# A change to a kernel

A Trainium2 kernel in raw Bass. Each change is traced through the code before it is run; then its result is given, and at the end why.

## The inputs

From the reference program:

~~~python
D_MODEL = 1024
BATCH = 1
SEQ = 512
DEPTH = 1
POOL_WIDTH = D_MODEL // 2
POOL_WINDOWS = (2, 4, 8, 16)
N_POOL_GROUPS = len(POOL_WINDOWS)
POOL_GROUP = POOL_WIDTH // N_POOL_GROUPS
HEAD_DIM = 64
N_HEADS = (D_MODEL // 2) // HEAD_DIM
N_KV = 2
HEADS_PER_KV = N_HEADS // N_KV
Q_WIDTH = N_HEADS * HEAD_DIM
KV_WIDTH = N_KV * HEAD_DIM
CMP_STRIDE = 16
CMP_BLOCK = 2 * CMP_STRIDE
CMP_HIDDEN = 4 * HEAD_DIM
SLC_BLOCK = 64
N_SELECT = 16
WINDOW = 512
Q_BLOCK = SLC_BLOCK
ALIBI_MAX = 8.0
MIX_SIZES = (POOL_WIDTH, Q_WIDTH, KV_WIDTH, KV_WIDTH, KV_WIDTH, KV_WIDTH, KV_WIDTH, KV_WIDTH, 3 * N_HEADS, 2 * D_MODEL)
MIX_IN = sum(MIX_SIZES)
V_SLOTS = (3, 5, 7)
D_FF = 2816
ALPHA = (2.0 * DEPTH) ** 0.25
BETA = (8.0 * DEPTH) ** -0.25
LN_EPS = 1e-5
NEG = -1e30
FORCE = 1e9
kernel_name = 'hybrid_pool_nsa_macaron_block'
~~~

The reference program's inputs, by name, type and shape:

~~~text
x: float32 [1, 512, 1024]
c: float32 [1, 1024]
ln_in_g: float32 [1024]
ln_in_b: float32 [1024]
w_ada: float32 [1, 1024, 9216]
b_ada: float32 [1, 9216]
ffn1_w_in: float32 [1, 1024, 5632]
ffn1_w_out: float32 [1, 2816, 1024]
ln1_g: float32 [1, 1024]
ln1_b: float32 [1, 1024]
w_mix_in: float32 [1, 1024, 3864]
pool_w: float32 [1, 4, 128, 128]
pool_scale: float32 [1, 512]
cmp_pos_k: float32 [1, 32, 64]
cmp_k_w1: float32 [1, 2048, 256]
cmp_k_w2: float32 [1, 256, 64]
cmp_pos_v: float32 [1, 32, 64]
cmp_v_w1: float32 [1, 2048, 256]
cmp_v_w2: float32 [1, 256, 64]
w_branch_a: float32 [1, 512, 1024]
w_branch_b: float32 [1, 512, 1024]
w_mix_out: float32 [1, 1024, 1024]
ln2_g: float32 [1, 1024]
ln2_b: float32 [1, 1024]
ffn2_w_in: float32 [1, 1024, 5632]
ffn2_w_out: float32 [1, 2816, 1024]
ln3_g: float32 [1, 1024]
ln3_b: float32 [1, 1024]
~~~

## The kernel

This version passes the check below. Parts that the changes do not touch are left out, as marked.

~~~python
import math
from contextlib import ExitStack
import numpy as np
import concourse.bass as bass
from concourse import mybir
F32 = mybir.dt.float32
F32R = mybir.dt.float32r
ALU = mybir.AluOpType
ACT = mybir.ActivationFunctionType
AX = mybir.AxisListType
P = 128
D = 1024
T = 512
KT = D // P
TT = T // P
F = 2816
FT = F // P
# ... lines 18 to 31 left out
IN_PANELS = 2 * FT
# ... lines 33 to 43 left out
assert B_MIX % 4 == 0 and B_FFN2 % 4 == 0
C_BADA, C_LNG, C_LNB, C_PSCALE, C_C = 0, 72, 104, 136, 140
N_COLS = 148
# ... lines 47 to 58 left out
GROUP = 4
# ... lines 60 to 80 left out
O_X = SBUF_BASE
# ... lines 82 to 85 left out
O_WLO = O_WHI + 4 * 4096
O_ADARAW = O_WLO + 4 * 4096
O_ACC = O_ADARAW + 3 * 2048
O_SCR = O_ACC + 3 * 4096
O_REGION = O_SCR + 4 * 2048
O_CONST = O_REGION + 2 * FT * 4 * T
# ... lines 92 to 97 left out
def part(h):
    return slice(HALF * h, HALF * h + HALF)
# ... lines 100 to 103 left out
def need(eng, sem, value):
    if not isinstance(value, int) or value > 0:
        eng.wait_ge(sem, value)
def build(nc, xT, cols, ada_w, ada1, ffn_in, ffn_out, mix_w, pool_w, branch_w, mixout_w,
          w1, w2, pos, ident_in, dist_in, cbias_in, cmask_in, icnt_in, out):
    with ExitStack() as ctx:
        def at(name, shape, offset, dt=F32):
            return nc.alloc_sbuf_tensor_at(name, shape, dt, offset=offset)
        ctx.enter_context(nc.sbuf_tensor("whole", [P, 53200], F32))
        X = at("X", [P, KT, T], O_X)
# ... lines 114 to 118 left out
        ada_raw = at("ada_raw", [P, 3, 512], O_ADARAW)
        acc = at("acc", [P, 3, 1024], O_ACC)
        scr = at("scr", [P, 4, T], O_SCR)
        hh = at("hh", [P, KT, T], O_ADARAW)
        hbuf = at("hbuf", [P, KT, T], O_REGION + 20480)
        act_hi = at("act_hi", [P, FT, T], O_REGION, F32R)
        act_lo = at("act_lo", [P, FT, T], O_REGION + FT * 2048, F32R)
# ... lines 126 to 139 left out
        PT = at("PT", [P, 2, 2, PT_LEN], O_ADARAW)
# ... lines 141 to 164 left out
        ident = at("ident", [P, P], o)
        ones = at("ones", [P, P], o + 512)
        VC = at("VC", [P, P], o + 1024)
        colv = at("colv", [P, N_COLS], o + 1536)
        ada = at("ada", [P, 72], o + 2144)
        mod = at("mod", [P, 6, 8], o + 2432)
        cact = at("cact", [P, 8], o + 2624)
        posv = at("posv", [P, 2, PAIRS], o + 2688)
        w2s = at("w2s", [P, 2, HID_T, HEAD], o + 2816)
        icnt = at("icnt", [P, 4, 16], o + 3840)
        kcB = at("kcB", [P, 2 * N_CMP], o + 4096)
# ... lines 176 to 182 stand in the diff
        def sem(name):
            return ctx.enter_context(nc.semaphore(name))
        raw_landed = [sem(f"raw_landed{i}") for i in range(2)]
        ada_landed = [sem(f"ada_landed{i}") for i in range(3)]
        ada0_landed = [sem(f"ada0_landed{i}") for i in range(KT)]
        x_landed = [sem(f"x_landed{i}") for i in range(4)]
        ident_landed = sem("ident_landed")
        const_landed = sem("const_landed")
        cols_landed = sem("cols_landed")
        mixc_landed = sem("mixc_landed")
        out_stored = sem("out_stored")
        split_hi = sem("split_hi")
        split_done = sem("split_done")
        panels_used = sem("panels_used")
        memset_done = sem("memset_done")
        c_tanh = sem("c_tanh")
        ada_used = sem("ada_used")
# ... lines 200 to 205 stand in the diff
        q_added = sem("q_added")
        sq_done = sem("sq_done")
        x_squared = sem("x_squared")
        h0_made = sem("h0_made")
        h0_hi = sem("h0_hi")
        stats_ready = sem("stats_ready")
        stats_small = sem("stats_small")
        rows_ready = sem("rows_ready")
        rows_copied = sem("rows_copied")
        pick_made = sem("pick_made")
        cpad_made = sem("cpad_made")
# ... lines 217 to 301 left out
        ADA_BASE = {1: 0, "mix": 48, 2: 96}
        N_ADA = {1: 6, "mix": 6, 2: 2}
        ADA_CHUNK = {1: 2, "mix": 5, 2: 8}
        ADA_SLOT = {1: [0, 0, 0], "mix": [16, 16, 16], 2: [32, 32, 32]}
        def ada_slot_count(phase, step, q):
            per = 2 if N_ADA[phase] == 6 else 1
# ... lines 308 to 310 left out
        def chunk_base(n):
            return 0 if n == 1 else FT
        @block.sync
        def _(sp):
            def panel(p, src, width=1024, slot=None):
                need(sp, split_done, p - 1)
                sp.dma_start(raw[:, slot, 0:width], src).then_inc(raw_landed[slot], 16)
            def ada_unit(phase, step, q):
                u = ADA_BASE[phase] + N_ADA[phase] * step + q
                need(sp, ada_used, u - (2 if N_ADA[phase] == 6 else 1))
# ... lines 321 to 323 left out
            def feed_forward(n):
                base = in_base(n)
                def step(it, with_ada, with_panels=True):
                    for j in range(4):
                        c = 2 * it + 2 + j // 2
                        if with_panels:
                            panel(base + 4 * it + 4 + j, ffn_in[n - 1, c, j % 2, :, :], slot=j % 2)
                        if with_ada:
                            per = N_ADA[n]
                            for q in ([0, 1], [2], [3, 4], [5])[j]:
                                if q < per:
                                    ada_unit(n, it, q)
                if n == 2:
                    for p in range(GROUP):
                        need(sp, split_done, base + p - 1)
# ... lines 339 to 347 left out
                    for p in range(GROUP, 6):
                        need(sp, split_done, base + p - 1)
# ... lines 350 to 360 left out
                with sp.Fori(1, KT) as it:
                    step(it, True)
                with sp.Fori(KT, FT // 2 - 1) as it:
                    step(it, False)
                ob = base + IN_PANELS
                with sp.Fori(0, 2) as it:
                    for m4 in range(4):
                        off = 0
                        for j, kn in enumerate(OUT_SPLIT):
                            i = 3 * m4 + j
                            panel(ob + 12 * it + i,
                                  ffn_out[n - 1, 4 * it + m4, :, off * P:(off + kn) * P],
                                  width=kn * P, slot=i % 2)
                            off += kn
            for i in range(4):
                sp.dma_start(X[:, 2 * i:2 * i + 2, :], xT[:, 2 * i:2 * i + 2, :]).then_inc(
# ... lines 377 to 387 left out
            for i, name in enumerate(MIX):
# ... lines 389 to 391 left out
                elif i < GROUP:
                    need(sp, split_done, p - 1)
                    for k in range(2 * i, 2 * i + 2):
                        at_ = GROUP * (k % 2) * P
                        sp.dma_start(raw[:, p % 2, at_:at_ + GROUP * P].rearrange("p (m c) -> p m c", c=P),
# ... lines 397 to 410 left out
            for i in range(3 * KT):
                if i >= 3:
                    branch_panel(i + 2)
                for q in range(2 * (i % 3), 2 * (i % 3) + 2):
                    ada_unit("mix", i // 3, q)
# ... lines 416 to 419 left out
            for m in range(KT):
# ... lines 421 to 424 left out
                sp.dma_start(out[m, :, :], X[:, m, :]).then_inc(out_stored, 16)
            sp.wait_ge(out_stored, 16 * KT)
        @block.gpsimd
        def _(gp):
# ... lines 429 to 436 left out
            def splits(start, end):
# ... lines 438 to 444 left out
                with gp.Fori(head, tail) as it:
                    for slot in range(4):
                        split(4 * it + slot, slot)
# ... lines 448 to 495 left out
        @block.tensor
        def _(pe):
            def product(o_, wslot, kk, xh, xl, first, last):
                ws = slice(kk * P, (kk + 1) * P)
                pe.matmul(o_, w_hi[:, wslot, ws], xh, start=first, stop=False)
                pe.matmul(o_, w_hi[:, wslot, ws], xl, start=False, stop=False)
                return pe.matmul(o_, w_lo[:, wslot, ws], xh, start=False, stop=last)
            def panel_over_h(p, wslot, b, h_wait=None):
                pe.wait_ge(split_done, p + 1)
                for k in range(KT):
                    if h_wait is not None:
# ... lines 507 to 518 stand in the diff
                if k == 0:
                    pe.wait_ge(cpad_made, 1)
                if k >= 2:
                    pe.wait_ge(first_mod, k - 1)
                for r in range(KT):
                    q = r % 4
                    ins = pe.matmul(psum[32 * q:32 * q + 32, b, 0:2 * P], cpad[:, r, :],
                                    ada_first[k][:, r, :], start=(r < 4), stop=(r >= 4))
                ins.then_inc(first_rows, 1)
            def first_modulation_cols(k):
                b = 6 + k % 2
                pe.wait_ge(first_rows_taken, k + 1)
# ... lines 531 to 534 left out
            def first_norm():
                for m in range(KT):
# ... lines 537 to 539 left out
                    pe.matmul(psum[q:q + 32, 0, :], ones[:, 0:32], X[:, m, :], start=(m < 2), stop=(m >= 6))
# ... lines 541 to 551 left out
            def first_norm_row(i):
                pe.wait_ge(stats_small, i + 1)
                for t in range(TT):
                    ins = pe.matmul(psum[:, 2 + i, t * P:(t + 1) * P], st[:, (0, 5)[i], t:t + 1].broadcast_to([P, P]),
                                    ident[:, :], start=True, stop=True)
                ins.then_inc(rows_ready, 1)
            def last_norm():
# ... lines 559 to 563 left out
                def turn(t, tiles):
                    for m in tiles:
                        ins = pe.transpose(psum[:, 2 * t + m // 4, (m % 4) * P:(m % 4) * P + P],
                                           X[:, m, t * P:(t + 1) * P], ident[:, :])
# ... lines 568 to 571 left out
                columns(7, 0, X[:, KT - 1, :]).then_inc(last_columns, 1)
# ... lines 573 to 580 left out
                for m in range(KT):
# ... lines 582 to 585 left out
                    for t in range(TT):
                        ins = pe.transpose(psum[:, 2 * (m % 4) + half, t * P:(t + 1) * P],
                                           tokens[:, t, m * P:(m + 1) * P], ident[:, :])
                    ins.then_inc(turned_back, 1)
            def turned_sums(L, h):
                late = len(LATE[L])
                for i, added in enumerate((sum_half, q_half)):
                    pe.wait_ge(added, ZH0[L] + late * (h + 1))
                    for t in range(2):
                        to = HALF * i + P * t
                        ins = pe.transpose(psum[:, SUM_BANK, to:to + P], scr[:, i, HALF * h + P * t:HALF * h + P * t + P],
                                           ident[:, :])
                ins.then_inc(stats_ready, 1)
            def rows(L, h):
                pe.wait_ge(stats_small, 2 * L + h + 1)
                for i in range(2):
                    for t in range(2):
                        to = HALF * i + P * t
                        ins = pe.transpose(psum[:, ROW_BANK[L][h], to:to + P],
                                           st[:, (7, 6)[i], 2 * h + t:2 * h + t + 1].broadcast_to([P, P]), ident[:, :])
# ... lines 606 to 629 left out
            def feed_forward(n):
                base, cb = in_base(n), chunk_base(n)
                def chunk(it, c2, b, taken=None):
                    c = 2 * it + c2
                    need(pe, hidden_made, cb + c - 1 if taken is None else taken)
                    for gu in range(2):
                        panel_over_h(base + 2 * c + gu, 2 * c2 + gu, b + gu)
                if n == 1:
# ... lines 638 to 652 left out
                    chunk(1, 1, 6, 0)
                    chunk(2, 0, 0, cb + 1)
                    chunk(2, 1, 2, cb + 2)
                else:
# ... lines 657 to 659 left out
                        if k % 4 == 0:
                            pe.wait_ge(split_done, base + GROUP + k // 4 + 1)
                        for gu in range(2):
                            ins = product(bank(gu), k // 4, 2 * (k % 4) + gu, h_hi[:, k, :], h_lo[:, k, :],
                                          k == 0, k == KT - 1)
                        if k % 4 == 3:
                            ins.then_inc(panels_used, 1)
                    chunk(1, 1, 6, 0)
                    chunk(2, 0, 0, cb + 3)
                    chunk(2, 1, 2, cb + 2)
                with pe.Fori(3, FT // 2) as it:
# ... lines 671 to 684 stand in the diff
                        for j, kn in enumerate(OUT_SPLIT):
                            i = 3 * m4 + j
                            pe.wait_ge(split_done, ob + 12 * it + i + 1)
                            if it == 0 and m4 == 0:
                                pe.wait_ge(act_split, cb + k + kn)
                            for kk in range(kn):
                                ins = product(bank(4 + m4 % 2), i % 4, kk, act_hi[:, k, :],
                                              act_lo[:, k, :], k == 0, k == FT - 1)
                                k += 1
# ... lines 694 to 700 stand in the diff
                        k = 0
                        for j, kn in enumerate(OUT_SPLIT):
                            if h == 0:
                                pe.wait_ge(split_done, ob + 21 + j + 1)
                            for kk in range(kn):
                                ins = product(psum[:, 5 - h, part(h)], 1 + j, kk, act_hi[:, k, part(h)],
                                              act_lo[:, k, part(h)], k == 0, k == FT - 1)
                                if h == 1 and kk == kn - 1:
                                    ins.then_inc(panels_used, 1)
                                elif k == FT - 1:
                                    ins.then_inc(half_made, 1)
# ... lines 712 to 722 left out
            pe.wait_ge(ident_landed, 16)
# ... lines 724 to 757 left out
            for t in range(TT):
                ins = pe.transpose(psum[:, 4, P * t:P * t + P], vT[:, 0, t * P:(t + 1) * P], ident[:, :])
# ... lines 760 to 763 left out
            for kt in range(HID_T):
                ins = pe.transpose(psum[:, 3, P * kt:P * kt + P], scr[:, 0, P * kt:P * kt + P], ident[:, :])
# ... lines 766 to 790 left out
            def score(u, t):
# ... lines 792 to 810 left out
                for hd in range(2):
                    rows = slice(64 * hd, 64 * hd + 64)
# ... lines 813 to 830 left out
            for g in range(GROUPS):
                pe.wait_ge(act_evac, MIX8.index("vslc") - 1 + g)
                for t in range(TT):
                    ins = pe.transpose(psum[:, 2 + g, P * t:P * t + P], vT[:, g, t * P:(t + 1) * P], ident[:, :])
                ins.then_inc(v_turned, 1)
                pe.wait_ge(poolout_split, g + 1)
                for t in range(TT):
                    ins = pe.transpose(psum[:, 4 + g, P * t:P * t + P],
                                       Pc[:, t, HPG * g:HPG * g + HPG, :].rearrange("p h n -> p (h n)"),
                                       ident[:, :])
                ins.then_inc(cmp_PT, 1)
            def turn(u, i):
# ... lines 843 to 856 left out
                for hd in heads:
                    for kt in range(t + 1):
                        ins = pe.transpose(psum[:, TURN_BANK[i % 3], col:col + P],
                                           Pr[:, u % 2, hd, P_OFF[t] + kt * P:P_OFF[t] + (kt + 1) * P], ident[:, :])
                        col += P
                ins.then_inc(turned, 1)
            def weigh(u):
                j, br = PAIR_UNITS[u]
                r = 32 * j
                halves = (slice(0, 64), slice(64, 128))
# ... lines 867 to 905 left out
            for m in range(KT):
# ... lines 907 to 913 left out
                    panel_over_h(p, p % 4, b)
                panel_over_h(p + 1, (p + 1) % 4, b + 1)
                p += 2
                if m == 0:
                    weigh(NPU - 1)
                pe.wait_ge(split_done, p + 1)
                for k in range(4):
                    product(bank(b + 2), p % 4, k, pool_hi[:, k, :], pool_lo[:, k, :], k == 0, k == 3)
                if m == 0:
                    pe.wait_ge(o_split, HPG)
                for k in range(4):
# ... lines 925 to 935 stand in the diff
                for k in range(KT):
                    if m == 0:
                        pe.wait_ge(br_split, k + 1)
# ... lines 939 to 945 stand in the diff
                    if h == 0 and i < 2:
                        pe.wait_ge(z_done, Z0[2] + m - 1)
                    else:
                        pe.wait_ge(sum_half, ZH0[2] + 3 * h + i - 1)
                    if h == 0:
                        pe.wait_ge(split_done, p + 1)
                    for k in range(KT):
                        ins = product(psum[:, (m + h) % 2, part(h)], p % 4, k, mixed_hi[:, k, part(h)],
                                      mixed_lo[:, k, part(h)], k == 0, k == KT - 1)
                        if k == KT - 1:
                            ins.then_inc(panels_used if h else half_made, 1)
# ... lines 957 to 960 left out
        def _(act):
            chain = [0]
            def link(ins):
                chain[0] += 1
                ins.then_inc(act_chain, 1)
                act.wait_ge(act_chain, chain[0])
            def split(p, slot, filled):
                act.wait_ge(raw_landed[slot % 2], 16 * filled)
                need(act, panels_used, p - 3)
# ... lines 970 to 979 left out
            def square(L, m):
# ... lines 981 to 983 left out
                act.activation(scr[:, 2 + m % 2, :], X[:, m, :], ACT.Square).then_inc(sq_done, 1)
# ... lines 985 to 988 left out
            def norm():
# ... lines 990 to 993 left out
                def make_h(m):
                    act.wait_ge(xhat_done, m + 1)
                    act.wait_ge(first_mod, m + 1)
                    act.activation(hbuf[:, m, :], X[:, m, :], ACT.Identity,
# ... lines 998 to 1024 left out
            def scale_x(L, m):
                act.wait_ge(xhat_done, (8, 24, 40)[L] if L else m + 1)
                act.activation(X[:, m, :], X[:, m, :], ACT.Identity,
                               bias=mod[:, 3, m:m + 1], scale=mod[:, 2, m:m + 1]).then_inc(x_scaled, 1)
            def square_half(L, i, h):
# ... lines 1030 to 1035 left out
                act.activation(to, X[:, m, part(h)], ACT.Square).then_inc(sq_half, 1)
            def norm_halves(L):
# ... lines 1038 to 1043 left out
                def make_first(h):
                    act.wait_ge(xhat_done, 8 + 16 * (L - 1) + 8 * h + 1)
                    act.activation(h_hi[:, 0, part(h)], X[:, 0, part(h)], ACT.Identity,
                                   bias=mod[:, 1, 0:1], scale=mod[:, 0, 0:1]).then_inc(h_hi_done, 1)
                def make(h, m):
                    act.wait_ge(xhat_done, 8 + 16 * (L - 1) + 8 * h + m + 1)
                    to = psum[:, LOW_BANK[L], 0:HALF] if m in LOW_DVE[h] else hh[:, m, part(h)]
                    act.activation(to, X[:, m, part(h)], ACT.Identity,
# ... lines 1052 to 1092 left out
            def last_norm():
                act.wait_ge(z_done, Z0[3] + 8)
                act.wait_ge(q_added, QA0[3] + 6)
                for h in range(2):
                    act.activation(scr[:, 3, part(h)], X[:, KT - 1, part(h)], ACT.Square).then_inc(sq_last, 1)
# ... lines 1098 to 1106 left out
                for m in LAST_ACT:
                    act.wait_ge(turned_back, m + 1)
                    act.activation(X[:, m, :], bank(2 * (m % 4) + m // 4), ACT.Identity,
                                   bias=mod[:, 3, m:m + 1], scale=mod[:, 2, m:m + 1]).then_inc(last_act, 1)
            def feed_forward(n):
                base, cb = in_base(n), chunk_base(n)
                def chunk(it, c2, b=None):
                    c = 2 * it + c2
                    if not (isinstance(c, int) and c == 0):
                        act.wait_ge(hidden_made, cb + c)
                        act.activation(act_hi[:, c - 1, :] if isinstance(c, int) else
                                       act_hi[:, bass.ds(c - 1, 1), :].rearrange("p o t -> p (o t)"),
                                       scr[:, 1 - c2, :], ACT.Copy).then_inc(act_hi_done, 1)
                    if b is None:
                        split(base + 2 * c + 3, (2 * c2 + 3) % 4, late_loads(base, 1) + c + 1)
                        act.wait_ge(panels_used, base + 2 * c + 1)
                    need(act, act_split, cb + c - 1)
                    act.activation(scr[:, c2, :], bank(2 * c2 if b is None else b), ACT.Tanh,
                                   scale=0.5).then_inc(tanh_done, 1)
                    if b is None:
                        split(base + 2 * c + 4, 2 * c2, late_loads(base, 0) + c + 2)
                if n == 1:
                    split_before(base + 5)
                    act.wait_ge(panels_used, base + FIRST)
                    for c in range(FIRST // 2):
                        chunk(c // 2, c % 2, 2 * c)
                        if c == 0:
                            split_before(base + 6)
                else:
                    split_before(base + 4)
                    act.wait_ge(panels_used, base + GROUP)
                    chunk(0, 0, 2)
                    split_before(base + 5)
                    chunk(0, 1, 4)
                    split_before(base + 6)
                    act.wait_ge(panels_used, base + 6)
                    chunk(1, 0, 0)
# ... lines 1144 to 1146 left out
                chunk(1, 1, 6)
                split(p + 1, (p + 1) % 4, loads_of(p + 1))
                with act.Fori(2, FT // 2) as it:
                    chunk(it, 0)
                    chunk(it, 1)
                todo[0] = base + IN_PANELS + 3
                act.wait_ge(hidden_made, cb + FT)
                act.activation(act_hi[:, FT - 1, :], scr[:, (FT - 1) % 2, :], ACT.Copy).then_inc(act_hi_done, 1)
            act.dma_start(colv[:, :], cols[:, :]).then_inc(cols_landed, 16)
            act.dma_start(ident[:, :], ident_in[:, :]).then_inc(ident_landed, 16)
            act.wait_ge(cols_landed, 16)
            act.activation(cact[:, :], colv[:, C_C:C_C + 8], ACT.Tanh, scale=0.5).then_inc(c_tanh, 1)
            act.preload_act_table(ACT.Sqrt)
            for m in range(0, KT, 2):
                act.wait_ge(x_landed[m // 2], 16)
                act.activation(hbuf[:, m, :], X[:, m, :], ACT.Square).then_inc(sq_done, 1)
# ... lines 1163 to 1170 left out
            def taken(name):
# ... lines 1172 to 1177 left out
            def take_q(j):
                wait_used(taken(f"q{j}"))
# ... lines 1180 to 1184 left out
            wait_used(taken("u2"))
# ... lines 1186 to 1188 left out
            wait_used(taken("gate"))
# ... lines 1190 to 1205 left out
            def take_k(br, name):
                wait_used(taken(name))
# ... lines 1208 to 1235 left out
            def take_v(v, name):
                act.wait_ge(panels_used, taken(name))
                act.activation(vT[:, v, :], bank(MIX_BANK[name]), ACT.Copy).then_inc(act_evac, 1)
            split_before(taken("vslc"))
            take_v(0, "vslc")
            for g in range(4):
                act.wait_ge(pool_mixed, g + 1) if g < 3 else act.wait_ge(panels_used, taken("poolw"))
                act.activation(pool_hi[:, g, :], bank(4 + g), ACT.Copy,
                               scale=colv[:, C_PSCALE + g:C_PSCALE + g + 1]).then_inc(poolout_hi, 1)
# ... lines 1245 to 1295 left out
        def _(dve):
            chain = [0]
            def link(ins):
                chain[0] += 1
                ins.then_inc(dve_chain, 1)
                dve.wait_ge(dve_chain, chain[0])
            summed = [0]
            def sums(L, m):
                if m == 0 or m == KT - 1:
                    return
                if m > 1:
                    dve.wait_ge(s_added, summed[0])
                summed[0] += 1
                dve.wait_ge(z_done, Z0[L] + m + 1)
                a = X[:, 0, :] if m == 1 else scr[:, 0, :]
                dve.tensor_tensor(scr[:, 0, :], a, X[:, m, :], ALU.add).then_inc(s_added, 1)
            def squares(L, m):
                dve.wait_ge(sq_done, Q0[L] + m + 1)
                if m > 1:
# ... lines 1315 to 1328 stand in the diff
                if L < 3:
                    sh = ada[:, 24 * L:24 * L + 8]
                    sc = ada[:, 24 * L + 8:24 * L + 16]
                    link(dve.tensor_scalar(mod[:, 5, :], sc, 1.0, None, ALU.add))
                    dve.scalar_tensor_tensor(mod[:, 0, :], mod[:, 5, :], -0.5, g, ALU.mult, ALU.mult)
                    link(dve.tensor_tensor(mod[:, 1, :], mod[:, 5, :], b, ALU.mult))
                    dve.tensor_scalar(mod[:, 2, :], g, -0.5 * ALPHA, None, ALU.mult)
                    dve.tensor_scalar(mod[:, 3, :], b, ALPHA, None, ALU.mult)
                    dve.tensor_tensor(mod[:, 1, :], mod[:, 1, :], sh, ALU.add).then_inc(mod_ready, 1)
                else:
                    dve.tensor_scalar(mod[:, 2, :], g, -0.5, None, ALU.mult)
                    dve.tensor_scalar(mod[:, 3, :], b, 1.0, None, ALU.mult).then_inc(mod_ready, 1)
            def first_norm():
# ... lines 1342 to 1347 left out
                dve.tensor_scalar(stats[:, 20:24], stats[:, 16:20], 0.0, EPS, ALU.max, ALU.add).then_inc(var_done, 1)
# ... lines 1349 to 1354 left out
            def last_norm():
                dve.wait_ge(stats_ready, 5)
                link(dve.tensor_copy(st[:, 1, :], psum[:, 6, 0:2 * TT:2]))
                for h in range(2):
                    dve.wait_ge(sq_last, h + 1)
                    dve.tensor_tensor(scr[:, 1, part(h)], scr[:, 1, part(h)], scr[:, 3, part(h)],
                                      ALU.add).then_inc(q_last, 1)
                dve.wait_ge(last_columns, 1)
                dve.tensor_tensor(st[:, 0, :], st[:, 1, :], psum[:, 7, 0:2 * TT:2], ALU.add).then_inc(stats_small, 1)
# ... lines 1364 to 1367 left out
                dve.tensor_scalar(st[:, 3, :], st[:, 3, :], 0.0, EPS, ALU.max, ALU.add).then_inc(var_done, 1)
# ... lines 1369 to 1376 left out
            def late_part(L, i):
# ... lines 1378 to 1381 left out
                dve.tensor_tensor(scr[:, 0, :], scr[:, 0, :], X[:, m, :], ALU.add).then_inc(s_added, 1)
            def late_tile(L, i, h):
# ... lines 1384 to 1391 left out
                dve.scalar_tensor_tensor(X[:, m, part(h)], psum[:, late_bank(L, i, h), part(h)], mod[:, 4, m:m + 1],
                                         X[:, m, part(h)], ALU.mult, ALU.add).then_inc(z_half, 1)
            def late_sum(L, i, h):
# ... lines 1395 to 1397 left out
                dve.scalar_tensor_tensor(scr[:, 0, part(h)], psum[:, late_bank(L, i, h), part(h)], mod[:, 4, m:m + 1],
                                         scr[:, 0, part(h)], ALU.mult, ALU.add).then_inc(sum_half, 1)
            def late_square(L, i, h):
# ... lines 1401 to 1408 left out
                dve.tensor_tensor(scr[:, 1, part(h)], src, scr[:, 1, part(h)], ALU.add).then_inc(q_half, 1)
            def variance(L, h):
                ts = slice(2 * h, 2 * h + 2)
# ... lines 1412 to 1414 left out
                link(dve.tensor_reduce(stats[:, 0:4].rearrange("p (i t) -> p i t", i=2),
                                       bank(SUM_BANK).rearrange("p (i t c) -> p i t c", i=2, c=P), AX.X, ALU.add))
# ... lines 1417 to 1420 left out
                dve.tensor_scalar(stats[:, 8:10], stats[:, 6:8], 0.0, EPS, ALU.max, ALU.add).then_inc(var_done, 1)
            def factor(L, h):
                ts = slice(2 * h, 2 * h + 2)
# ... lines 1424 to 1430 left out
            def normalize(L, h, m):
# ... lines 1432 to 1434 left out
                dve.tensor_tensor(X[:, m, part(h)], X[:, m, part(h)], psum[:, b, 0:HALF], ALU.subtract).then_inc(scaled, 1)
                dve.wait_ge(scaled, n)
                dve.tensor_tensor(X[:, m, part(h)], X[:, m, part(h)], psum[:, b, HALF:], ALU.mult).then_inc(xhat_done, 1)
            def first_h(L, h):
                dve.wait_ge(mod_ready, L + 1)
                dve.wait_ge(xhat_done, 8 + 16 * (L - 1) + 8 * h + 1)
                link(dve.tensor_scalar(psum[:, LOW_BANK[L] if h else SUM_BANK, 0:HALF], X[:, 0, part(h)],
                                       mod[:, 0, 0:1], mod[:, 1, 0:1], ALU.mult, ALU.add))
# ... lines 1443 to 1494 left out
            def last_tokens():
# ... lines 1496 to 1505 left out
                for m in range(KT):
                    if m not in LAST_ACT:
                        dve.wait_ge(turned_back, m + 1)
                        dve.tensor_scalar(X[:, m, :], bank(2 * (m % 4) + m // 4), mod[:, 2, m:m + 1],
                                          mod[:, 3, m:m + 1], ALU.mult, ALU.add).then_inc(last_dve, 1)
            def ada_unit(phase, step, q):
                u = ADA_BASE[phase] + N_ADA[phase] * step + q
                dve.wait_ge(ada_landed[q % 3], 16 * ada_slot_count(phase, step, q))
                a = acc[:, q // 2, (q % 2) * 512:(q % 2) * 512 + 512]
# ... lines 1515 to 1518 left out
                if isinstance(step, int) and step == 0:
                    dve.tensor_scalar(a, ada_raw[:, q % 3, :], sc, None, ALU.mult).then_inc(ada_used, 1)
                else:
                    dve.wait_ge(ada_used, u - N_ADA[phase] + 1)
                    dve.scalar_tensor_tensor(a, ada_raw[:, q % 3, :], sc, a, ALU.mult, ALU.add).then_inc(ada_used, 1)
            def feed_forward(n):
# ... lines 1525 to 1533 left out
                def chunk(it, c2, with_ada, b=None):
                    c = 2 * it + c2
                    if not (isinstance(c, int) and c == 0):
                        lo(c - 1, 1 - c2)
                    dve.wait_ge(tanh_done, cb + c + 1)
                    b0 = 2 * c2 if b is None else b
                    dve.scalar_tensor_tensor(scr[:, c2, :], scr[:, c2, :], 1.0, bank(b0),
                                             ALU.add, ALU.mult).then_inc(gated, 1)
                    per = N_ADA[n] // 2
                    units = range(per * c2, per * c2 + per) if with_ada else ()
                    if b is None:
                        for q in units:
                            ada_unit(n, it, q)
                    dve.wait_ge(gated, cb + c + 1)
                    first = FIRST if n == 1 else GROUP
                    dve.wait_ge(panels_used, base + (first if b is not None and 2 * c < first else 2 * c + 2))
                    dve.tensor_tensor(scr[:, c2, :], scr[:, c2, :], bank(b0 + 1), ALU.mult).then_inc(hidden_made, 1)
                    if b is not None:
                        for q in units:
# ... lines 1553 to 1584 stand in the diff
                    dve.wait_ge(x_scaled, 8 * (L - 1) + m + 1)
                    dve.scalar_tensor_tensor(X[:, m, :], bank(y_bank + m % 2), mod[:, 4, m:m + 1], X[:, m, :],
                                             ALU.mult, ALU.add).then_inc(z_done, 1)
                    sums(L, m)
                    if L < 3 and 1 <= m <= len(LATE[L]):
                        late_part(L, m - 1)
                if L < 3:
                    squares(L, tiles - 1)
            dve.memset(pick[:, :], 0.0).then_inc(pick_made, 1)
            dve.wait_ge(pick_made, 1)
            for q in range(4):
                dve.memset(pick[32 * q:32 * q + 1, q // 2:q // 2 + 1], 1.0 / D).then_inc(pick_made, 1)
            dve.wait_ge(c_tanh, 1)
            link(dve.scalar_tensor_tensor(cact[:, :], cact[:, :], 1.0, colv[:, C_C:C_C + 8], ALU.add, ALU.mult))
# ... lines 1599 to 1601 left out
            g0, b0 = colv[:, C_LNG:C_LNG + 8], colv[:, C_LNB:C_LNB + 8]
            link(dve.tensor_scalar(first_b[:, :], colv[:, C_BADA + 8:C_BADA + 16], 1.0, None, ALU.add))
# ... lines 1604 to 1606 left out
            for m in range(1, KT, 2):
                dve.wait_ge(x_landed[m // 2], 16)
                dve.tensor_tensor(hbuf[:, m, :], X[:, m, :], X[:, m, :], ALU.mult).then_inc(x_squared, 1)
            dve.wait_ge(x_summed, 1)
            dve.tensor_copy(sqsum[:, :], bank(0)).then_inc(x_sums_taken, 1)
            def first_columns(k):
                dve.wait_ge(first_cols, k + 1)
                shift_, scale_ = psum[:, 6 + k % 2, 2 * P:2 * P + 1], psum[:, 6 + k % 2, 2 * P + 2:2 * P + 3]
                link(dve.scalar_tensor_tensor(mod[:, 5, k:k + 1], scale_, first_b[:, k:k + 1], b0[:, k:k + 1],
                                              ALU.add, ALU.mult))
                dve.scalar_tensor_tensor(mod[:, 0, k:k + 1], scale_, first_b[:, k:k + 1], mod[:, 4, k:k + 1],
                                         ALU.add, ALU.mult)
                dve.scalar_tensor_tensor(mod[:, 1, k:k + 1], shift_, colv[:, C_BADA + k:C_BADA + k + 1],
                                         mod[:, 5, k:k + 1], ALU.add, ALU.add).then_inc(first_mod, 1)
# ... lines 1621 to 1624 left out
            def first_tile(m):
# ... lines 1626 to 1629 left out
                dve.tensor_tensor(X[:, m, :], X[:, m, :], scr[:, 2, :] if m else bank(2),
                                  ALU.subtract).then_inc(scaled, 1)
                if m == 0:
# ... lines 1633 to 1636 left out
                    for h in range(2):
                        dve.scalar_tensor_tensor(psum[:, 4 + h, part(h)], X[:, 0, part(h)], mod[:, 0, 0:1],
                                                 psum[:, 3, part(h)], ALU.mult, ALU.mult).then_inc(h0_made, 1)
                    for h in range(2):
                        dve.wait_ge(h_hi_done if h else h0_hi, 1)
                        ins = dve.scalar_tensor_tensor(h_lo[:, 0, part(h)], psum[:, 4 + h, part(h)], mod[:, 1, 0:1],
                                                       h_hi[:, 0, part(h)].bitcast(F32), ALU.add, ALU.subtract)
                    ins.then_inc(h_split, 1)
                dve.wait_ge(scaled, m + 1)
                dve.tensor_tensor(X[:, m, :], X[:, m, :], scr[:, 3, :] if m else bank(3),
# ... lines 1647 to 1664 left out
            def taken(name):
# ... lines 1666 to 1673 left out
            for kv, name in enumerate(("kc", "vc")):
                dve.wait_ge(panels_used, B_MIX + GROUP)
                for half in range(2):
                    for r in range(2):
                        for g in range(GROUPS):
# ... lines 1679 to 1681 left out
                            pp = posv[64 * r:64 * r + 64, kv:kv + 1, 8 * half:8 * half + 8]\
                                .rearrange("p o i -> p i o").broadcast_to([64, 8, 32])
                            ins = dve.tensor_tensor(dst, src, pp, ALU.add)
                            if r == 1:
                                ins.then_inc(kv_blocks, 1)
            for g, w in enumerate(WINDOWS):
# ... lines 1688 to 1692 left out
                link(dve.tensor_tensor(s[:, 1:528], u[:, 1:528], u[:, 0:527], ALU.add))
                step = 2
                cur, oth = s, scr[:, 2:4, :].rearrange("p a t -> p (a t)")
                while step < w:
                    lo_ = 2 * step - 1
                    link(dve.tensor_tensor(oth[:, lo_:528], cur[:, lo_:528], cur[:, lo_ - step:528 - step], ALU.add))
# ... lines 1699 to 1715 left out
            link(dve.tensor_scalar(sq, sq, GELU_B, 1.0, ALU.mult, ALU.add))
# ... lines 1717 to 1719 left out
            dve.scalar_tensor_tensor(scr[:, 0, 0:256], sq, 1.0, hb, ALU.add, ALU.mult).then_inc(cmp_act, 1)
# ... lines 1721 to 1724 left out
            for g in range(GROUPS):
                rows = slice(64 * g, 64 * g + 64)
# ... lines 1727 to 1733 left out
            dve.tensor_scalar(G[:, :, :], gt, 0.5, 0.5, ALU.mult, ALU.add).then_inc(gates_taken, 1)
            Pv = Pc[:, :, :, 0:N_CMP]
            dve.wait_ge(mixc_landed, 16 * 5)
            for t in range(TT):
# ... lines 1738 to 1740 left out
                last = dve.tensor_tensor(Pc[:, t, :, 0:N_CMP].rearrange("p (g j) n -> p g j n", g=2), src,
                                         cbias[:, t, :, :].rearrange("p (g j) n -> p g j n", g=2), ALU.add)
            link(last)
            link(dve.tensor_reduce(cst[:, 0, :], Pv, AX.X, ALU.max))
            def over_blocks(v):
                return v.rearrange("p (h o) -> p h o", o=1).broadcast_to([P, TT * HEADS, N_CMP])
            Pm = Pc[:, :, :, :].rearrange("p t h n -> p (t h) n")[:, :, 0:N_CMP]
            dve.tensor_tensor(Pm, Pm, over_blocks(cst[:, 0, :]), ALU.subtract).then_inc(cmp_shifted, 1)
            def shift(u, t):
# ... lines 1750 to 1756 left out
                for hd in range(2):
                    n = 8 * u + 2 * t + hd
                    dve.tensor_tensor_reduce(Pr[:, u % 2, hd, P_OFF[t]:P_OFF[t] + w], bank(b + hd, w),
                                             abias[j % 2][:, hd, T - w:T], -1.0, 1e30, ALU.add, ALU.min,
                                             nmax[:, n:n + 1]).then_inc(shifted, 1)
            def scales(u, part):
                j, br = PAIR_UNITS[u]
                ts = (slice(0, 2), slice(2, 3), slice(3, 4))[part]
                cs = slice(8 * u + 2 * ts.start, 8 * u + 2 * ts.stop)
# ... lines 1766 to 1796 left out
            seen = cmask[:, :, 0:1].broadcast_to([P, TT, HEADS])
            link(dve.tensor_tensor(cst[:, 2, :].rearrange("p (t h) -> p t h", t=TT), G[:, :, 0:24:3], seen, ALU.mult))
            dve.wait_ge(cmp_exp, 1)
            link(dve.tensor_reduce(cst[:, 1, :], Pv, AX.X, ALU.add))
# ... lines 1801 to 1803 left out
            for g in range(4):
                dve.wait_ge(poolout_hi, g + 1)
                dve.scalar_tensor_tensor(pool_lo[:, g, :], bank(4 + g), colv[:, C_PSCALE + g:C_PSCALE + g + 1],
# ... lines 1807 to 1824 left out
                if s < NPU:
                    scales(s, 0)
                if s <= NPU and s != NPU - 1:
                    take_turned(s - 1, 3)
                if s < NPU:
                    shift(s, 3)
                    scales(s, 1)
            def mixed_lo_part(m):
                dve.wait_ge(br_hi, m + 1)
                dve.tensor_tensor(mixed_lo[:, m, :], tab[:, m % 2, 0, :], mixed_hi[:, m, :].bitcast(F32),
                                  ALU.subtract).then_inc(br_split, 1)
            for m in range(KT):
# ... lines 1837 to 1842 stand in the diff
                    dve.scalar_tensor_tensor(tab[:, m % 2, q, :], tab[:, m % 2, q, :], 1.0, bank(b + 2 + q),
                                             ALU.add, ALU.mult).then_inc(br_gated, 1)
                dve.wait_ge(br_gated, 2 * m + 2)
                dve.tensor_tensor(tab[:, m % 2, 0, :], tab[:, m % 2, 0, :], tab[:, m % 2, 1, :],
                                  ALU.add).then_inc(br_mixed, 1)
                mixed_lo_part(m)
            residual(2, 5, 0.5, lambda m: B_MIXOUT + m + 1)
            norm_halves(2)
            feed_forward(2)
            ob2 = B_FFN2 + IN_PANELS
            residual(3, 8, 0.25, lambda m: ob2 + 3 * m + 3)
            last_norm()
# ... lines 1855 to 1858 left out
def _constants():
# ... lines 1860 to 1872 left out
    return {"ident": np.eye(P, dtype=np.float32), "dist": dist, "cbias": np.ascontiguousarray(cb),
            "cmask": np.ascontiguousarray(cm), "icnt": np.ascontiguousarray(np.broadcast_to(ic, (P, 4, 16)))}
# ... lines 1875 to 1877 left out
    at = {f"u{g}": np.arange(P) + P * g for g in range(4)}
# ... lines 1879 to 1881 left out
        at[n] = np.arange(P) + kv0 + P * i
# ... lines 1883 to 1887 left out
def kernel(**inputs):
# ... lines 1889 to 1901 left out
    def ffn_in(w):
        panels = np.stack([_tiles(w[:, :F]), _tiles(w[:, F:])], axis=1).reshape(2 * FT, P, KT, P)
        first = panels[:FIRST].transpose(2, 0, 1, 3).reshape(FIRST, KT, P, P).transpose(0, 2, 1, 3)
        return np.concatenate([first, panels[FIRST:]]).reshape(FT, 2, P, D)
# ... lines 1906 to 1921 left out
    ins = {}
    for name in arrays:
        arrays[name] = np.ascontiguousarray(arrays[name])
        ins[name] = nc.dram_tensor(f"in_{name}", arrays[name].shape, F32, kind="ExternalInput").ap()
    out = nc.dram_tensor("out_0", (KT, P, T), F32, kind="ExternalOutput").ap()
    build(nc, *[ins[n] for n in ("xT", "cols", "ada_w", "ada1", "ffn_in", "ffn_out", "mix_w", "pool_w", "branch_w",
                                 "mixout_w", "w1", "w2", "pos", "ident", "dist", "cbias", "cmask", "icnt")], out)
# ... lines 1929 to 1931 left out
~~~

## The check

Each version is built for the chip and then run in the instruction-level simulator with its race detector on. The run must end, and the outputs must be finite and agree with the reference within bounds. A version can fail by a data race, a semaphore race, a deadlock, NaN or inf, wrong values, a read of memory that it has not written, or a refusal by the build. The simulator fills memory that was never written with NaN and refuses most reads of bytes that still belong to an earlier tile.

## Change 1, to the kernel above

~~~diff
--- before.py
+++ after.py
@@ -176,7 +176,10 @@
         st = at("st", [P, 8, TT], o + 4352)
         colp = at("colp", [P, 24], o + 4480)
         inv = at("inv", [P, 4], o + 4576)
-        assert o + 4592 <= 229376
+        fold = at("fold", [P, P], o + 4608)
+        folded = at("folded", [P, 3, 32], o + 5120)
+        assert o + 5504 <= 229376
+        blocked = at("blocked", [P, 1024], O_ADARAW)
         psum = ctx.enter_context(nc.psum_tensor("psum", [P, 8, T], F32))
         def bank(n, w=T):
             return psum[:, n, 0:w]
@@ -200,6 +203,9 @@
         ada_acc_start = sem("ada_acc_start")
         ada_cols = sem("ada_cols")
         ada_taken = sem("ada_taken")
+        ada_blocked = sem("ada_blocked")
+        ada_folded = sem("ada_folded")
+        fold_made = sem("fold_made")
         dve_chain = sem("dve_chain")
         act_chain = sem("act_chain")
         s_added = sem("s_added")
@@ -507,12 +513,11 @@
                         pe.wait_ge(h_split, h_wait + k + 1)
                     ins = product(bank(b), wslot, k, h_hi[:, k, :], h_lo[:, k, :], k == 0, k == KT - 1)
                 ins.then_inc(panels_used, 1)
-            def turn_modulation(s, b, taken):
-                need(pe, ada_taken, taken)
-                for m in range(8):
-                    ins = pe.transpose(psum[:, b + m // 4, (m % 4) * P:(m % 4) * P + P],
-                                       acc[:, s, m * P:(m + 1) * P], ident[:, :])
-                ins.then_inc(ada_cols, 1)
+            def sum_modulation(b, chunks, folded_by):
+                pe.wait_ge(fold_made, 1)
+                pe.wait_ge(ada_folded, folded_by)
+                pe.matmul(psum[:, b, 0:32 * chunks], fold[:, :], folded[:, 0:chunks, :].rearrange("p s b -> p (s b)"),
+                          start=True, stop=True).then_inc(ada_cols, 1)
             def first_modulation_rows(k):
                 b = 6 + k % 2
                 pe.wait_ge(ada0_landed[k], 16)
@@ -671,14 +676,12 @@
                     chunk(it, 0, 0)
                     chunk(it, 1, 2)
                 ob = base + IN_PANELS
-                pe.wait_ge(ada_used, ADA_BASE[n] + 8 * N_ADA[n])
                 zb = Z0[1 if n == 1 else 3]
-                ada0 = 0 if n == 1 else 6
                 def out_tiles(it):
+                    if it == 0:
+                        sum_modulation(6, N_ADA[n] // 2, 3 if n == 1 else 7)
                     for m4 in range(3 if it == 1 and n == 1 else 4):
                         m = 4 * it + m4
-                        if it == 0 and m4 < N_ADA[n] // 2:
-                            turn_modulation(m4, 6, ada0 + m4)
                         if not isinstance(it, int) or m >= 2:
                             pe.wait_ge(z_done, zb + m - 1)
                         k = 0
@@ -694,7 +697,7 @@
                             ins.then_inc(panels_used, 1)
                 out_tiles(0)
                 out_tiles(1)
-                pe.wait_ge(ada_taken, ada0 + N_ADA[n] // 2)
+                pe.wait_ge(ada_taken, 1 if n == 1 else 3)
                 if n == 1:
                     for h in range(2):
                         pe.wait_ge(z_done, 6 + h)
@@ -925,11 +928,9 @@
                     ins = product(bank(b + 3), p % 4, 4 + k, o_hi[:, k, :], o_lo[:, k, :], k == 0, k == 3)
                 ins.then_inc(panels_used, 1)
             pe.wait_ge(br_mixed, KT - 1)
-            pe.wait_ge(ada_used, ADA_BASE["mix"] + 8 * N_ADA["mix"])
+            sum_modulation(2, 3, 6)
             for m in range(LATE[2][0]):
                 p = B_MIXOUT + m
-                if m < 3:
-                    turn_modulation(m, 2, 3 + m)
                 if m >= 2:
                     pe.wait_ge(z_done, Z0[2] + m - 1)
                 pe.wait_ge(split_done, p + 1)
@@ -939,7 +940,7 @@
                     ins = product(bank(m % 2), p % 4, k, mixed_hi[:, k, :], mixed_lo[:, k, :],
                                   k == 0, k == KT - 1)
                 ins.then_inc(panels_used, 1)
-            pe.wait_ge(ada_taken, 6)
+            pe.wait_ge(ada_taken, 2)
             for h in range(2):
                 for i, m in enumerate(LATE[2]):
                     p = B_MIXOUT + m
@@ -1315,14 +1316,22 @@
                     dve.wait_ge(q_added, QA0[L] + m - 1)
                 a = scr[:, 2, :] if m == 1 else scr[:, 1, :]
                 dve.tensor_tensor(scr[:, 1, :], a, scr[:, 2 + m % 2, :], ALU.add).then_inc(q_added, 1)
-            def modulation(b, chunk):
-                for i in range(2):
-                    ins = dve.tensor_reduce(colp[:, 4 * i:4 * i + 4],
-                                            bank(b + i).rearrange("p (m c) -> p m c", c=P), AX.X, ALU.add)
-                link(ins)
-                dve.tensor_tensor(ada[:, 8 * chunk:8 * chunk + 8], colp[:, 0:8],
-                                  colv[:, C_BADA + 8 * chunk:C_BADA + 8 * chunk + 8],
-                                  ALU.add).then_inc(ada_taken, 1)
+            turned_chunks = [0]
+            def fold_modulation(s):
+                if turned_chunks[0]:
+                    dve.wait_ge(ada_folded, turned_chunks[0])
+                turned_chunks[0] += 1
+                dve.transpose(blocked[:, :], acc[:, s, :]).then_inc(ada_blocked, 1)
+                dve.wait_ge(ada_blocked, turned_chunks[0])
+                dve.tensor_reduce(folded[:, s, :], blocked[:, :].rearrange("p (b i) -> p b i", i=32),
+                                  AX.X, ALU.add).then_inc(ada_folded, 1)
+            def modulation(b, chunk, chunks):
+                for q in range(4):
+                    at_ = slice(32 * q, 32 * q + 32)
+                    cols_ = slice(8 * chunk, 8 * (chunk + chunks))
+                    ins = dve.tensor_tensor(ada[at_, cols_], psum[at_, b, q:32 * chunks:4],
+                                            colv[at_, C_BADA + cols_.start:C_BADA + cols_.stop], ALU.add)
+                ins.then_inc(ada_taken, 1)
             def norm_columns(L):
                 g = colv[:, C_LNG + 8 * L:C_LNG + 8 * L + 8]
                 b = colv[:, C_LNB + 8 * L:C_LNB + 8 * L + 8]
@@ -1553,32 +1562,41 @@
                             ada_unit(n, it, q)
                 for q in range(N_ADA[n]):
                     ada_unit(n, 0, q)
+                if n == 1:
+                    dve.wait_ge(ident_landed, 16)
+                    link(dve.tensor_reduce(fold[:, 0:32], ident[:, :].rearrange("p (q c) -> p c q", q=4), AX.X, ALU.add))
+                    dve.tensor_copy(fold[:, 32:].rearrange("p (q c) -> p q c", c=32),
+                                    fold[:, 0:32].rearrange("p (o c) -> p o c", o=1).broadcast_to([P, 3, 32])
+                                    ).then_inc(fold_made, 1)
                 for c in range(4):
                     chunk(c // 2, c % 2, c >= 2, 2 * c if n == 1 else (2, 4, 0, 6)[c])
                 with dve.Fori(2, KT) as it:
                     chunk(it, 0, True)
                     chunk(it, 1, True)
-                with dve.Fori(KT, FT // 2) as it:
-                    chunk(it, 0, False)
-                    chunk(it, 1, False)
+                for it in range(KT, FT // 2 - 1):
+                    for c2 in range(2):
+                        chunk(it, c2, False)
+                        s = 2 * (it - KT) + c2
+                        if s < N_ADA[n] // 2:
+                            dve.wait_ge(ada_used, ADA_BASE[n] + 7 * N_ADA[n] + 2 * s + 2)
+                            fold_modulation(s)
+                for c2 in range(2):
+                    chunk(FT // 2 - 1, c2, False)
                 lo(FT - 1, (FT - 1) % 2)
             def residual(L, gate_chunk, factor, used):
                 chunks = 1 if L == 3 else 3
                 y_bank, mod_bank = (0, 2) if L == 2 else (4, 6)
-                cols0 = {1: 0, 2: 3, 3: 6}[L]
                 tiles = LATE[L][0] if L < 3 else KT
                 for m in range(tiles):
                     if m >= 2:
                         squares(L, m - 1)
-                    if m < chunks:
-                        dve.wait_ge(ada_cols, cols0 + m + 1)
-                        modulation(mod_bank, gate_chunk + m)
                     if m == 0:
-                        dve.wait_ge(ada_taken, cols0 + 1)
+                        dve.wait_ge(ada_cols, L)
+                        modulation(mod_bank, gate_chunk, chunks)
+                        dve.wait_ge(ada_taken, L)
                         link(dve.tensor_scalar(mod[:, 4, :], ada[:, 8 * gate_chunk:8 * gate_chunk + 8], factor,
                                                None, ALU.mult))
                     if m == 3:
-                        dve.wait_ge(ada_taken, cols0 + chunks)
                         dve.wait_ge(x_scaled, 8 * L)
                         norm_columns(L)
                     dve.wait_ge(panels_used, used(m))
@@ -1837,6 +1855,9 @@
                 b = 4 * (m % 2)
                 for q in range(6):
                     ada_unit("mix", m, q)
+                    if m == KT - 1 and q % 2:
+                        dve.wait_ge(ada_used, ADA_BASE["mix"] + 7 * N_ADA["mix"] + q + 1)
+                        fold_modulation(q // 2)
                 dve.wait_ge(panels_used, B_BRANCH + 3 * m + 3)
                 for q in range(2):
                     dve.wait_ge(br_tanh, 2 * m + q + 1)
~~~

### Trace

1. Hunks in order.
- Allocations: `fold` (512 B) at o+4608, `folded` (384 B) at o+5120, `blocked` [P,1024] F32 at `O_ADARAW`; new limit o+5504.
- Semaphores `ada_blocked`, `ada_folded`, `fold_made`.
- PE: `turn_modulation` (eight transposes per chunk) becomes `sum_modulation`, one matmul of `fold` by `folded`.
- PE feed_forward: the call sits at it == 0, bank 6; the `ada_used` wait goes; `ada_taken` targets become 1 and 3.
- PE mix: the call uses bank 2 after `br_mixed`; `ada_taken` target becomes 2.
- DVE: `fold_modulation(s)` and a new `modulation`.
- DVE feed_forward: `fold` is built, and the last Fori is unrolled with folds at it 8 and 9.
- DVE residual: one `ada_cols` wait.
- DVE mix loop: at m == 7, a fold after each odd q.

2. Space. From `O_X`: X 16384, h_hi and h_lo presumably 32768, raw 8192, w_hi 16384, w_lo 16384, ada_raw 6144, acc 12288, scr 8192, region 2·22·2048 = 90112. That makes 206848. The base's line is left out; `whole` takes 212800 B, and 229376 − 212800 = 16576 bounds the base if `whole` fits. Then 16576 + 206848 + 5504 = 228928, which is 448 B under 229376. The layout of the omitted lines is assumed, but nothing printed suggests a refusal.

3. Is the new arithmetic right? The Vector transpose works in 32×32 blocks by the Trainium skill's VectorE page. So blocked[32q+i, 32b+j] = acc[32q+j, 32b+i]. The reduce over the innermost 32 gives folded[32q+i, s, b], the sum over j. `fold[:, 0:32]` sums identity columns c, c+32, c+64 and c+96, so fold[p,c] = 1 where p and c agree mod 32; the copy repeats it three times. The matmul then sums four quadrants into out[c, 32s+b]. Output column 128m+32q+i has b = 4m+q, and `psum[at_, b, q:32 * chunks:4]` picks exactly those, 8·chunks of them: 24 for chunks = 3, 8 for chunks = 1. The values are right. The matmul writes at most 96 fp32 columns of one bank, which is legal, with start=True.

4. Counts. FFN1 folds s = 0..2 (it 8: s 0, 1; it 9: s 2, and s 3 skipped), so `ada_folded` is 3. Mix adds three, reaching 6; FFN2 has N_ADA/2 = 1, reaching 7. PE waits 3, 6, 7. `ada_cols` goes 1, 2, 3 and DVE waits L. `ada_taken` goes 1, 2, 3 and the PE waits match. No cycle: the folds precede residual on DVE, and the matmul precedes the first output tile on PE. Unrolled trips it = 8, 9, 10 give c = 16..21, the same chunks as before; `lo` is left out, but its int form was already used by earlier chunks.

5. PSUM banks. In FFN1 bank 6 last held chunk(1,1,6), consumed long before the out panels, whose tiles use banks 4 and 5. In mix, bank 2 was used by m = 6 (b = 0); PE waits `br_mixed` 7, raised by DVE after it gated that bank. The m = 7 work sits in banks 4..7. This closes.

6. Rewriting `folded`: FFN1's matmul reads it, raises `ada_cols`, and DVE waits on that in residual before any mix fold. FFN2's fold follows residual(2) likewise. `fold` is written once; its build waits `ident_landed`, and PE waits `fold_made`.

7. Who else uses the bytes of `blocked`? It covers 4096 B from `O_ADARAW`, exactly ada_raw slots 0 and 1 of three (2048 B each). In FFN1, units 0..47 are all issued by DVE before it = 8. For s = 0 the wait is 0+42+2 = 44 while units 45 and 46 read slots 0 and 1; those are older DVE instructions, whose landing waits were passed, with chunk(8,0) and its `gated` wait between. No ada DMA of phase 1 is outstanding then. The SP's next ada units are for mix, u = 48 and up, behind the FFN1 output panels and their `split_done` waits in SP order. Those later panels depend on output-phase consumption, after the folds. FFN1 holds.

8. FFN2: wait 96+14+2 = 112, which is all 16 units. No later ada load exists. It also holds.

9. Mix, m = 7. DVE issues q = 0 (u = 48+42 = 90), q = 1 (u = 91), waits `ada_used` ≥ 48+42+1+1 = 92, then runs `dve.transpose(blocked[:, :], acc[:, 0, :])`, writing slots 0 and 1. Are the loads for q = 3 and q = 4 of the same step held back? Both land in those slots: DVE reads `ada_raw[:, q % 3, :]`, so q = 3 uses slot 0 and q = 4 slot 1. The SP side has `need(sp, ada_used, u - (2 ...))`: u = 93 goes once `ada_used` ≥ 91, that is after q = 0 alone; u = 94 goes at 92, after q = 1. SP still passes branch_panel(24) at i = 22 first, and nothing there or in `need` names `ada_blocked` or `ada_folded`.

10. So the DMA into slot 0 for unit 93 is released at 91, and the transpose into the same bytes starts at 92, without an edge between them in either direction. DVE's wait on `ada_landed[0]` for q = 3 stands after fold_modulation(0), so it does not order the fold after the load. If the load lands first, the transpose destroys weights that q = 3 needs; if it lands later, it may overwrite `blocked` before the reduce reads it. The unit 94 load into slot 1 conflicts in the same way.

11. The second fold, after q = 3, waits for `ada_used` 94. Unit 94's load was permitted at 92 and can still be writing slot 1 as the transpose writes `blocked`. The third fold, after q = 5, is past every load of the phase and is safe. The DMA's destination line (321 to 323) is left out, but the slot DVE reads and the per-slot `ada_landed` fix it.

12. Weighing. Layout, algebra, counts and banks hold. The fault is the alias of `blocked` on the live ada_raw ring in the mix phase, where loads for q = 3 and 4 run ahead of the fold. Wrong values may follow, yet the unordered DMA write against the Vector write and read is there on every schedule, and a race detector meets it first. The forecast is a data race.

Verdict before the run: it fails with a data race (chance of passing: 5 in 100).

### Result

The version failed with a data race.

~~~text
RaceCondition: Single-core race (core 0)
WRITE(blocked_122) without proper synchronization with prior op WRITE(ada_raw_55) that updates ada_landed0 to 512, but this WRITE only waited on ada_landed0 >= 496. The prior op is SDMA packets on HWDGE queue of SP (qSPDynamicHW) engines 0,1,2,3,4,5,6,7,8,9,10,11,12,13,14,15 (#220 on engine 0).
Prior Instruction I-597 :  SP DMACopy wait:S[ada_used]>=91 out=[dt.float32@ada_raw_55_set:[[1536, 128], [1, 512]]] in=[dt.float32@in_ada_w_set+8264192:[[9216, 128], [1, 512]]] queue=qSPDynamicHW mode=Copy oob_is_err=True cce_op=AluOpType.bypass single_packet=False ant_dge_precooked=True  update:S[ada_landed0]+=16
Current Instruction I-8023 : DVE StreamTranspose wait:S[ada_folded]>=3 out=[dt.float32@blocked_122_set:[[1024, 128], [1, 1024]]] in=[dt.float32@acc_56_set:[[3072, 128], [1, 1024]]]  update:S[ada_blocked]++1
~~~

## Trying a fix

Steps 9 to 11 found this: `ada_landed0` 512 is the q = 3 load at m == 7, released at `ada_used` 91, while DVE had only waited for 496, q = 0's. The mix folds must follow all six units' landing waits and reads; moving them keeps `blocked` in place.

~~~diff
--- before.py
+++ after.py
@@ -1856,7 +1856,8 @@
                 for q in range(6):
                     ada_unit("mix", m, q)
-                    if m == KT - 1 and q % 2:
-                        dve.wait_ge(ada_used, ADA_BASE["mix"] + 7 * N_ADA["mix"] + q + 1)
-                        fold_modulation(q // 2)
+                if m == KT - 1:
+                    dve.wait_ge(ada_used, ADA_BASE["mix"] + KT * N_ADA["mix"])
+                    for s in range(3):
+                        fold_modulation(s)
                 dve.wait_ge(panels_used, B_BRANCH + 3 * m + 3)
                 for q in range(2):
~~~

DVE passes the landing waits of all mix loads and `ada_used` 96 before its first write of `blocked`. Counts stay 3, 6, 7. Unit 96 may pass its own test at 95, but it likely stands behind FFN2 panels whose splits need mixout products, which follow the PE wait for `ada_folded` 6. The left-out SP lines and a hidden fault in the later phases remain the risk, and it looks small. Chance of passing: 86 in 100.

The patched version passed the check.

The run confirms that the mix folds no longer meet the loads of `ada_raw`, and that the counts 3, 6 and 7 close; the patched version was not run on a chip. The patch cures the fault. It gives up the folds between the units of the last mix step: the first two now wait for q = 5 too, which reads slot 2, outside `blocked`. So the fix did not need all six units, as the text before the diff has it: the loads that conflict are those for q = 3 and q = 4. That unit 96 stays behind the folds rests partly on left-out SP lines.

## Why change 1 failed

The deciding rule is the Trainium skill's, from its DMA page: only the full completion count of a load shows that its data has landed. Before the change only loads wrote through the name `ada_raw`; the Vector engine read a slot after its landing wait, and `ada_used` held back the load that reused it. By that page a chip could be harmed too, with `blocked` overwritten before the reduce or weights destroyed before they are read. How often is not run.

The trace in hindsight. Steps 9 and 10 decided it, and both hold; the message confirms exactly that pair.

Step 7 asks who else uses these bytes but omits `hh` and `PT`, both also placed at `O_ADARAW`. Step 2 assumed sizes from left-out lines, and the slot in step 10 rested on a left-out destination line, which the message now confirms. Steps 10 and 11 also name unit 94 in slot 1, a conflict of the same alias. The message does not report it. The patched version lacks it too, because its folds come after that unit has been read. The pass supports the algebra, counts and banks of steps 3 to 5 in the simulator.

To carry over. When a new scratch buffer is laid over a DMA landing ring, compare the count that releases each prefetch with the point where the scratch is written, including the loads of the same step that the consumer has not yet waited for.
